# A change to a kernel

A Trainium2 kernel in raw Bass. Each change is traced through the code before it is run; then its result is given, and at the end why.

## The inputs

From the reference program:

~~~python
D_MODEL = 1024
BATCH = 1
SEQ = 2048
DEPTH = 1
DN_HEADS = 4
DN_HEAD_DIM = 128
DN_WIDTH = DN_HEADS * DN_HEAD_DIM
DN_CONV = 5
DN_CHUNK = 64
N_DIR = 2
SWA_Q_HEADS = 8
SWA_KV_HEADS = 2
SWA_HEAD_DIM = 64
SWA_WIDTH = SWA_Q_HEADS * SWA_HEAD_DIM
SWA_KV_WIDTH = SWA_KV_HEADS * SWA_HEAD_DIM
WINDOW = 128
BLOCK = 128
ROPE_THETA = 10000.0
EPS = 1e-6
MIX_WIDTH = DN_WIDTH + SWA_WIDTH
SPLITS = (DN_WIDTH, DN_WIDTH, DN_WIDTH, DN_WIDTH, N_DIR * DN_HEADS, N_DIR * DN_HEADS,
          SWA_WIDTH, SWA_KV_WIDTH, SWA_KV_WIDTH, SWA_WIDTH)
IN_WIDTH = 4 * DN_WIDTH + 2 * N_DIR * DN_HEADS + 2 * SWA_WIDTH + 2 * SWA_KV_WIDTH
CHUNK = 64
N_LEFT_CHUNKS = 8
BAND = (N_LEFT_CHUNKS + 1) * CHUNK
ATT_HEADS = 8
ATT_HEAD_DIM = 64
D_ATT = ATT_HEADS * ATT_HEAD_DIM
D_CONV = D_MODEL // 2
CONV_WIDTH = 3
MAX_REL = 128
N_REL = 2 * MAX_REL + 1
NEG_BIG = -1e30
IN_SIZES = (D_ATT, D_ATT, D_ATT, D_ATT, D_CONV, D_CONV, D_CONV, D_CONV, D_MODEL, D_MODEL)
IN_COLS = sum(IN_SIZES)
def setup_inputs(seed=0):
    out = dict(first_inputs(seed))
    for name, value in second_inputs(seed + 1).items():
        if name != "x":
            out[name + "_2"] = value
    return out
def setup_inputs(seed=0):
    import zlib
    import numpy as np
    out = dict(_drawn_inputs(seed))
    spreads = {}
    factors = {'norm_w': 3.812,
     'dn_out_norm_w': 19.309,
     'swa_q_norm_w': 8.0,
     'swa_k_norm_w': 8.0,
     'swa_sinks': 8.0,
     'rel_bias_2': 64.0,
     'conv_b_2': 64.0,
     'norm_g_2': 8.0,
     'w_att_out_2': 5.694}
    for name, (base, spread) in spreads.items():
        noise = np.random.default_rng([zlib.crc32(name.encode()), seed]).standard_normal(out[name].shape)
        drawn = base * np.exp(spread * noise) if base else spread * noise
        out[name] = __import__('jax').numpy.asarray(drawn.astype(out[name].dtype))
    for name, factor in factors.items():
        out[name] = (out[name] * factor).astype(out[name].dtype)
    return out
~~~

## The kernel

This version passes the check below. Parts that the changes do not touch are left out, as marked.

~~~python
from contextlib import ExitStack
import numpy as np
import concourse.bass as bass
from concourse import mybir
F32 = mybir.dt.float32
F32R = mybir.dt.float32r
I32 = mybir.dt.int32
ALU = mybir.AluOpType
ACT = mybir.ActivationFunctionType
AX_X = mybir.AxisListType.X
P = 128
SEQ = 2048
TILES = SEQ // P
DM = 1024
KT = DM // P
EPS = 1e-6
NCOL = 512
GROUPS = SEQ // NCOL
DN_HEADS = 4
DN_W = DN_HEADS * P
DN_TAPS = 5
DN_TILES = 3 * DN_W // P
GATES = 8
# ... lines 24 to 35 left out
START = 1
# ... lines 37 to 48 left out
    def sb(self, name, shape, dt=F32):
        return self.stack.enter_context(self.nc.sbuf_tensor(f"{self.name}_{name}", shape, dt))
    def ps(self, name, shape):
        return self.stack.enter_context(self.nc.psum_tensor(f"{self.name}_{name}", shape, F32))
    def sem(self, name):
        self.used.append(self.nc.alloc_semaphore(f"{self.name}_{name}"))
        engines = (self.nc.gpsimd, self.nc.scalar, self.nc.vector, self.nc.tensor, self.nc.sync)
        engines[len(self.used) % len(engines)].sem_inc(self.used[-1], START)
        return self.used[-1]
    def sems(self, name, n):
        return [self.sem(f"{name}{i}") for i in range(n)]
def split_products(nc, out, parts, first=True, last=True):
    n = len(parts)
    for i, (ah, al, bh, bl) in enumerate(parts):
        nc.tensor.matmul(out, ah, bh, start=(first and i == 0), stop=False)
        nc.tensor.matmul(out, ah, bl, start=False, stop=False)
        mm = nc.tensor.matmul(out, al, bh, start=False, stop=(last and i == n - 1))
    return mm
def of_pair(j, t):
    return 2 * j + t, t % 2, j + t // 2
def tile_pairs(eng, step, peel=1):
    H = TILES // 2
    with eng.Fori(0, H - peel) as j:
# ... lines 72 to 76 left out
def norm_transpose(nc, name, x, norm_row, consts, hi, lo):
    with Ctx(nc, name) as c:
# ... lines 79 to 85 left out
        w_in = c.sem("w_in")
# ... lines 87 to 94 left out
        hi_ready = c.sems("hi_ready", 4)
        lo_ready = c.sems("lo_ready", 4)
        block = c.stack.enter_context(nc.Block())
        N = TILES // 4
        def pairs(eng, step, first=lambda: None):
            first()
            with eng.Fori(0, N - 1) as j:
                for p in range(2):
                    step(j, p, True)
            for p in range(2):
                step(N - 1, p, p == 0)
# ... lines 106 to 108 left out
        def _(sp):
            for s in S:
                sp.dma_start(xb[s][:], x[s]).then_inc(x_in[s], 16)
                if s == 1:
                    sp.dma_start(wrow[:], norm_row.to_broadcast([P, DM])).then_inc(w_in, 16)
                    sp.dma_start(ident[:], consts[:, C_ID * P:(C_ID + 1) * P]).then_inc(const_in, 16)
            with sp.Fori(0, N - 1) as j:
# ... lines 116 to 120 left out
        def _(act):
            def roots(j, p):
                q = p % 2
                for e, (s, u, at) in enumerate(slots(j, p)):
                    act.wait_ge(x_in[s], 16 * u + 16 + START)
                    act.wait_ge(turned[s], u + START)
                    nc.scalar.activation(xs[s][:], xb[s][:], ACT.Square,
                                         accum_out=stat[q][:, 0, e:e + 1]).then_inc(sumsq[q], 1)
                act.wait_ge(var_ready[q], j + p // 2 + 1 + START)
                nc.scalar.activation(stat[q][:, 2, :], stat[q][:, 1, :], ACT.Sqrt).then_inc(rms_ready[q], 1)
            def step(j, p, more):
                if more:
                    roots(j, p + 1)
                for s, u, at in slots(j, p):
                    act.wait_ge(turned[s], u + 1 + START)
                    nc.scalar.copy(hi[:, :, bass.ds(at, P)], pt[s][:].rearrange("p (k t) -> p k t", k=KT)).then_inc(
                        hi_ready[s], 1)
            pairs(act, step, lambda: roots(0, 0))
        @block.vector
        def _(dve):
            def norms(j, p):
                q = p % 2
                u = j + p // 2
                dve.wait_ge(sumsq[q], 2 * u + 2 + START)
                nc.vector.tensor_scalar(stat[q][:, 1, :], stat[q][:, 0, :], 1.0 / DM, EPS, ALU.mult,
                                        ALU.add).then_inc(var_ready[q], 1)
                dve.wait_ge(rms_ready[q], u + 1 + START)
                nc.vector.reciprocal(stat[q][:, 3, :], stat[q][:, 2, :]).then_inc(rstd_ready[q], 1)
                dve.wait_ge(rstd_ready[q], u + 1 + START)
                for e, (s, u, at) in enumerate(slots(j, p)):
                    nc.vector.scalar_tensor_tensor(out=xs[s][:], in0=xb[s][:], scalar=stat[q][:, 3, e:e + 1],
                                                   in1=wrow[:], op0=ALU.mult, op1=ALU.mult).then_inc(xs_ready[s], 1)
            def step(j, p, more):
                if more:
                    norms(j, p + 1)
                for s, u, at in slots(j, p):
                    dve.wait_ge(hi_ready[s], u + 1 + START)
                    nc.vector.tensor_tensor(lo[:, :, bass.ds(at, P)], pt[s][:].rearrange("p (k t) -> p k t", k=KT),
                                            hi[:, :, bass.ds(at, P)].bitcast(F32), ALU.subtract).then_inc(
                                                lo_ready[s], 1)
            dve.wait_ge(w_in, 16 + START)
            pairs(dve, step, lambda: norms(0, 0))
        @block.tensor
        def _(pe):
            pe.wait_ge(const_in, 16 + START)
            with pe.Fori(0, N) as j:
                for s in S:
                    pe.wait_ge(xs_ready[s], j + 1 + START)
                    pe.wait_ge(lo_ready[s], j + START)
                    for k in range(KT):
                        at = slice(k * P, (k + 1) * P)
                        mm = nc.tensor.transpose(pt[s][:, at], xs[s][:, at], ident[:])
                    mm.then_inc(turned[s], 1)
def weight_tiles(c):
    raw = [c.sb(f"wraw{s}", [P, KT, P]) for s in range(2)]
    whi = [c.sb(f"whi{s}", [P, KT, P], F32R) for s in range(2)]
    wlo = [c.sb(f"wlo{s}", [P, KT, P], F32R) for s in range(2)]
    return raw, whi, wlo
def feature_tile(nc, out, whi, wlo, hi, lo):
    for g in range(GROUPS):
        at = slice(g * NCOL, (g + 1) * NCOL)
        mm = split_products(nc, out[:, at], [(whi[:, k, :], wlo[:, k, :], hi[:, k, at], lo[:, k, at])
                                             for k in range(KT)])
# ... lines 184 to 189 stand in the diff
        pre = [c.sb(f"pre{s}", [P, SEQ + 2 * PAD]) for s in range(2)]
        acc = [c.sb(f"acc{s}", [P, SEQ]) for s in range(2)]
        pp = [c.ps(f"pp{s}", [P, SEQ]) for s in range(2)]
        w_in = c.sems("w_in", 2)
        hi_ready = c.sems("hi_ready", 2)
        lo_ready = c.sems("lo_ready", 2)
        product = c.sems("product", 2)
        copied = c.sems("copied", 2)
        edges = c.sem("edges")
# ... lines 199 to 277 stand in the diff
        whi = c.sb("whi", [P, KT, width], F32R)
        wlo = c.sb("wlo", [P, KT, width], F32R)
        ob = [c.sb(f"ob{s}", [P, width]) for s in range(2)]
        pp = [c.ps(f"pp{s}", [P, NCOL]) for s in range(2)]
        w_in = c.sems("w_in", 4)
        hi_ready = c.sems("hi_ready", 4)
        lo_ready = c.sems("lo_ready", 4)
        product = c.sems("product", 2)
        copied = c.sems("copied", 2)
        stored = c.sems("stored", 2)
        block = c.stack.enter_context(nc.Block())
        H = TILES // 2
        pieces = [slice(a * KT // 4, (a + 1) * KT // 4) for a in range(4)]
        @block.sync
        def _(sp):
            def store(g, t):
                sp.wait_ge(copied[t % 2], g * H + t // 2 + 1 + START)
                sp.dma_start(out[t, :, bass.ds(g * width, width)], ob[t % 2][:]).then_inc(stored[t % 2], 16)
            def step(g, more):
                if more:
                    for a, ks in enumerate(pieces):
                        sp.wait_ge(lo_ready[a], g + 1 + START)
                        sp.dma_start(raw[:, ks, :], w_groups[g + 1][:, ks, :]).then_inc(w_in[a], 16)
                for t in range(TILES):
                    store(g, t)
            for a, ks in enumerate(pieces):
                sp.dma_start(raw[:, ks, :], w_groups[0][:, ks, :]).then_inc(w_in[a], 16)
            if n_groups > 1:
                with sp.Fori(0, n_groups - 1) as g:
                    step(g, True)
            step(n_groups - 1, False)
            for s in range(2):
                sp.wait_ge(stored[s], 16 * H * n_groups + START)
        @block.scalar
        def _(act):
            with act.Fori(0, n_groups) as g:
                for s in range(2):
                    act.wait_ge(product[s], g * H + START)
                for a, ks in enumerate(pieces):
                    act.wait_ge(w_in[a], 16 * g + 16 + START)
                    nc.scalar.copy(whi[:, ks, :], raw[:, ks, :]).then_inc(hi_ready[a], 1)
                for t in range(TILES):
                    s = t % 2
                    act.wait_ge(product[s], g * H + t // 2 + 1 + START)
                    act.wait_ge(stored[s], g * (16 * H) + 16 * (t // 2) + START)
                    nc.scalar.activation(ob[s][:], pp[s][:, 0:width], func).then_inc(copied[s], 1)
        @block.vector
        def _(dve):
            with dve.Fori(0, n_groups) as g:
                for a, ks in enumerate(pieces):
                    dve.wait_ge(hi_ready[a], g + 1 + START)
                    nc.vector.tensor_tensor(wlo[:, ks, :], raw[:, ks, :], whi[:, ks, :].bitcast(F32),
                                            ALU.subtract).then_inc(lo_ready[a], 1)
        @block.tensor
        def _(pe):
            with pe.Fori(0, n_groups) as g:
                for t in range(TILES):
                    s = t % 2
                    at = slice(t * P, (t + 1) * P)
                    pe.wait_ge(copied[s], g * H + t // 2 + START)
                    for a, ks in enumerate(pieces):
                        if t == 0:
                            pe.wait_ge(lo_ready[a], g + 1 + START)
                        mm = split_products(nc, pp[s][:, 0:width],
                                            [(hi[:, k, at], lo[:, k, at], whi[:, k, :], wlo[:, k, :])
                                             for k in range(ks.start, ks.stop)], first=(a == 0), last=(a == 3))
                    mm.then_inc(product[s], 1)
def rows_prepare(nc, w_groups, hi, lo, rows, consts, qkv, pack):
    WR = ROW_GROUP
# ... lines 347 to 350 left out
    with Ctx(nc, "rp") as c:
        S = range(2)
        raw = [c.sb(f"wraw{s}", [P, 2, WR]) for s in S]
        whi = c.sb("whi", [P, KT, WR], F32R)
        wlo = c.sb("wlo", [P, KT, WR], F32R)
# ... lines 356 to 363 left out
        pp = [c.ps(f"pp{s}", [P, NCOL]) for s in S]
# ... lines 365 to 370 left out
        w_in = c.sems("w_in", 2)
        hi_ready = c.sems("hi_ready", 2)
        lo_ready = c.sems("lo_ready", 2)
        product = c.sems("product", 2)
        copied = c.sems("copied", 2)
# ... lines 376 to 395 left out
        def pieces(a):
            return slice(2 * a, 2 * a + 2)
        @block.sync
        def _(sp):
            def load_w(n):
                s = n % 2
                if n >= 2:
                    sp.wait_ge(lo_ready[s], n // 2 + START)
                sp.dma_start(raw[s][:], w_groups[n // 4][:, pieces(n % 4), :]).then_inc(w_in[s], 16)
# ... lines 405 to 422 left out
            def store_rows(u):
                s = u % 2
                g, t = divmod(u, TILES)
                sp.wait_ge(copied[s], u // 2 + 1 + START)
# ... lines 427 to 459 left out
        def _(pe):
# ... lines 461 to 471 left out
            def turn_fm(v):
# ... lines 473 to 475 left out
                for h in S:
                    at = slice(h * P, (h + 1) * P)
# ... lines 478 to 480 left out
            def unit(u, part):
                s = u % 2
                g, t = divmod(u, TILES)
                at = slice(t * P, (t + 1) * P)
                if part == 0:
                    pe.wait_ge(copied[s], u // 2 + START)
                for a in range(2 * part, 2 * part + 2):
                    if t == 0:
                        pe.wait_ge(lo_ready[a % 2], 2 * g + a // 2 + 1 + START)
                    mm = split_products(nc, pp[s][:, 0:WR], [(hi[:, k, at], lo[:, k, at], whi[:, k, :], wlo[:, k, :])
                                                             for k in range(2 * a, 2 * a + 2)],
                                        first=(a == 0), last=(a == 3))
                if part == 1:
                    mm.then_inc(product[s], 1)
            def gram(v):
# ... lines 496 to 499 left out
                for h in S:
                    at = slice(h * P, (h + 1) * P)
# ... lines 502 to 514 left out
        def _(act):
            def split_hi(n):
                s = n % 2
                act.wait_ge(w_in[s], 16 * (n // 2) + 16 + START)
                nc.scalar.copy(whi[:, pieces(n % 4), :], raw[s][:]).then_inc(hi_ready[s], 1)
            def front(v):
# ... lines 521 to 524 left out
                nc.scalar.copy(out[v % 2][:, 2, :], v_p[:, 0:2, :].rearrange("p h t -> p (h t)")).then_inc(v_copied, 1)
# ... lines 526 to 528 left out
            def evict(u):
                s = u % 2
                act.wait_ge(product[s], u // 2 + 1 + START)
                act.wait_ge(rows_stored[s], 16 * (u // 2) + START)
                nc.scalar.copy(ob[s][:], pp[s][:, 0:WR]).then_inc(copied[s], 1)
            split_hi(0)
            split_hi(1)
            front(0)
            split_hi(2)
            root(0)
            split_hi(3)
            for v in range(HALVES):
                s = v % 2
                if v == TILES:
                    evict(v - 1)
                    for n in range(4, 8):
                        split_hi(n)
# ... lines 546 to 553 left out
                nc.scalar.copy(out[s][:, 3:5, :], fm_p[:].rearrange("p (a h) t -> p a (h t)", a=2)).then_inc(fm_copied, 1)
                act.wait_ge(gram_done, v + 1 + START)
                nc.scalar.copy(out[s][:, 6, :], kk_p[:, 0:2, :].rearrange("p h t -> p (h t)")).then_inc(kk_copied, 1)
            evict(UNITS - 1)
        @block.vector
        def _(dve):
            def split_lo(n):
                s = n % 2
                dve.wait_ge(hi_ready[s], n // 2 + 1 + START)
                nc.vector.tensor_tensor(wlo[:, pieces(n % 4), :], raw[s][:], whi[:, pieces(n % 4), :].bitcast(F32),
                                        ALU.subtract).then_inc(lo_ready[s], 1)
            def front(v):
# ... lines 566 to 569 left out
                nc.vector.tensor_scalar(norm[:, 0, :], norm[:, 3, :], EPS, None, ALU.add).then_inc(eps_added, 1)
# ... lines 571 to 582 left out
            split_lo(0)
            split_lo(1)
            front(0)
            split_lo(2)
            split_lo(3)
            dve.wait_ge(const_in, 32 + START)
            for v in range(HALVES):
                s = v % 2
                if v == TILES:
                    for n in range(4, 8):
                        split_lo(n)
# ... lines 594 to 605 left out
def delta_gates(nc, consts, rows, dt_bias, a_log, gates):
    N = TILES * GATES
    with Ctx(nc, "dg") as c:
# ... lines 609 to 625 left out
        sums = c.ps("sums", [P, 2, NCOL])
# ... lines 627 to 630 left out
        stored = c.sem("stored")
# ... lines 632 to 648 left out
        def _(act):
# ... lines 650 to 659 left out
            for d in range(2):
                nc.scalar.activation(pk[:, d, :, GA + G_EREST, :], rest[:, :, 4 * d:4 * d + 4], ACT.Exp)
                act_ins = nc.scalar.activation(
                    pk[:, d, :, GA + G_ETOT, :],
                    sums[:, 1, 0:N].rearrange("p (t g) -> p t g", g=GATES)[:, :, 4 * d:4 * d + 4], ACT.Exp)
                act_ins.then_inc(act_step, 1)
            nc.scalar.copy(pk[:, 0, :, G_CUM, :], cum[:, :, 0:4])
            nc.scalar.copy(pk[:, 1, :, G_CUM, :], cum[:, :, 4:8]).then_inc(act_step, 1)
        @block.vector
        def _(dve):
            bc = [P, TILES, GATES]
            dve.wait_ge(loaded, 80 + START)
            nc.vector.tensor_tensor(x[:], logits[:, :, GATES:2 * GATES], bias[:].unsqueeze(1).to_broadcast(bc),
                                    ALU.add).then_inc(dve_step, 1)
# ... lines 674 to 678 left out
            nc.vector.tensor_scalar(e[:], e[:], 1.0, None, ALU.add).then_inc(dve_step, 1)
            dve.wait_ge(act_step, 4 + START)
            nc.vector.scalar_tensor_tensor(out=soft[:], in0=x[:], scalar=0.0, in1=ln[:], op0=ALU.max,
                                           op1=ALU.add).then_inc(dve_step, 1)
# ... lines 683 to 688 left out
            nc.vector.tensor_copy(cum[:].rearrange("p t g -> p (t g)"), sums[:, 0, 0:N]).then_inc(dve_step, 1)
            dve.wait_ge(dve_step, 8 + START)
            nc.vector.tensor_tensor(rest[:].rearrange("p t g -> p (t g)"), sums[:, 1, 0:N],
                                    cum[:].rearrange("p t g -> p (t g)"), ALU.subtract).then_inc(dve_step, 1)
            dve.wait_ge(act_step, 5 + START)
            for d in range(2):
                at = slice(4 * d, 4 * d + 4)
# ... lines 696 to 701 left out
        def _(pe):
            pe.wait_ge(dve_step, 7 + START)
            cums = sums[:, 0, 0:N].rearrange("p (t g) -> p t g", g=GATES)
            for d in range(2):
                at = slice(4 * d, 4 * d + 4)
                nc.tensor.matmul(cums[:, :, at], tri[:, d, :], g[:, :, at], start=True, stop=True).then_inc(pe_step, 1)
            nc.tensor.matmul(sums[:, 1, 0:N], tri[:, 2, :], g[:].rearrange("p t g -> p (t g)"), start=True,
                             stop=True).then_inc(pe_step, 1)
def delta_scan(nc, consts, z_masks, t1_masks, pack, gates, o):
# ... lines 711 to 716 left out
    at_half = [slice(g * HP, (g + 1) * HP) for g in B]
    cols = [slice(h * P, (h + 1) * P) for h in range(4)]
    with Ctx(nc, "ds") as c:
# ... lines 720 to 778 left out
        stored = c.sems("stored", 2)
# ... lines 780 to 812 left out
            def step(j, b, more):
                i = 2 * j + b
                if more > 2:
                    for d in D:
                        sp.wait_ge(m_done[d], i + 3 + START)
                        load_early(i + 3, d)
                for d in D:
                    sp.wait_ge(o_copied[d], i + 1 + START)
                    sp.dma_start(o[d, tile_of(d, i)], ob[d][:]).then_inc(stored[d], 16)
                    if more > 1:
                        sp.wait_ge(state_done[d], i + 1 + START)
                        load_pack(i + 2, b, d)
# ... lines 825 to 865 left out
            def step(j, b, more):
                i = 2 * j + b
                if more:
                    for d in D:
                        intra(i + 1, j + b, 1 - b, d)
                    for d in D:
                        gate_q(i + 1, 1 - b, d)
                    for d in D:
                        gate_v(i + 1, j + b, 1 - b, d)
                    for d in D:
                        gate_k(i + 1, 1 - b, d)
# ... lines 877 to 889 left out
        def _(dve):
            def lower(i, b, d):
                dve.wait_ge(decay_done[d], i + 1 + START)
                for h in range(4):
                    ins = nc.vector.scalar_tensor_tensor(out=neg_m[d][b][:, h, :], in0=kk[d][:, cols[h]],
# ... lines 895 to 919 left out
            def state_term(i, b, d):
# ... lines 921 to 923 left out
                for h in range(4):
                    ins = nc.vector.scalar_tensor_tensor(
                        out=vd[d][:, h, :], in0=ps[d][:, 2, cols[h]], scalar=gb[d][b][:, G_NBETAE, h:h + 1],
                        in1=vb[d][:, h, :], op0=ALU.mult, op1=ALU.add)
                ins.then_inc(vd_done[d], 1)
            def next_state(i, b, d):
                dve.wait_ge(kv_done[d], i + 1 + START)
                for h in range(4):
                    ins = nc.vector.scalar_tensor_tensor(out=state[d][:, h, :], in0=state[d][:, h, :],
                                                         scalar=gb[d][b][:, G_ETOT, h:h + 1],
                                                         in1=ps[d][:, 2, cols[h]], op0=ALU.mult, op1=ALU.add)
# ... lines 935 to 982 left out
        def _(act):
            def differences(i, d, pair):
# ... lines 985 to 988 left out
                for h in (2 * pair, 2 * pair + 1):
                    ins = nc.scalar.activation(dec[d][:, h, :], ps[d][:, 3, cols[h]], ACT.Abs, scale=-1.0,
# ... lines 991 to 998 left out
            def copy_u1(k, d):
                act.wait_ge(u1_turned[d], k + 1 + START)
                act.wait_ge(uf_copied[d], k + START)
                nc.scalar.copy(u[d][:], ps[d][:, 1, 0:4 * HP].rearrange("p (h t) -> p h t", h=4)).then_inc(
                    u_copied[d], 1)
            def copy_t(k, n, d):
# ... lines 1005 to 1007 left out
                if n == 1:
                    nc.scalar.copy(tt[d][:], turned).then_inc(t_copied[d], 1)
                else:
                    nc.scalar.copy(half(tt[d][rows], LEVELS[n], d), half(turned, LEVELS[n], d)).then_inc(t_copied[d], 1)
# ... lines 1012 to 1019 left out
            def copy_vnew(i, d):
                act.wait_ge(vnew_done[d], i + 1 + START)
                act.wait_ge(o_done[d], i + START)
                nc.scalar.copy(vnew[d][:], heads(ps[d][:, 2, :])).then_inc(vnew_copied[d], 1)
            def copy_o(i, d):
                act.wait_ge(o_done[d], i + 1 + START)
                act.wait_ge(stored[d], 16 * i + START)
                nc.scalar.copy(ob[d][:], ps[d][:, 3, :]).then_inc(o_copied[d], 1)
# ... lines 1028 to 1242 left out
def gates_rope(nc, w_tiles, hi, lo, gate_out, consts, rows, norm_row, cos, sin, out):
# ... lines 1244 to 1249 left out
    with Ctx(nc, "gr") as c:
        S = range(2)
        raw = c.sb("wraw", [P, KT, P])
        whi = [c.sb(f"whi{s}", [P, KT, P], F32R) for s in S]
        wlo = [c.sb(f"wlo{s}", [P, KT, P], F32R) for s in S]
# ... lines 1255 to 1267 left out
        pp = [c.ps(f"pp{s}", [P, NCOL]) for s in S]
        pt = [c.ps(f"pt{s}", [P, 1024]) for s in S]
        const_in = c.sem("const_in")
        w_in = c.sem("w_in")
        hi_ready = c.sems("hi_ready", 2)
        lo_ready = c.sems("lo_ready", 2)
        product = c.sems("product", 2)
        copied = c.sems("copied", 2)
        stored = c.sems("stored", 2)
# ... lines 1277 to 1295 left out
        def _(sp):
# ... lines 1297 to 1310 left out
            def load_w(n):
                sp.dma_start(raw[:], w_tiles[n]).then_inc(w_in, 16)
            def store(u):
                s = u % 2
                sp.wait_ge(copied[s], u // 2 + 1 + START)
                sp.dma_start(gate_out[u // 4, :, (u % 4) * NCOL:(u % 4 + 1) * NCOL], ob[s][:]).then_inc(stored[s], 16)
# ... lines 1317 to 1327 left out
            sp.wait_ge(lo_ready[0], 1 + START)
            load_w(1)
            for p in range(PAIRS):
# ... lines 1331 to 1336 left out
                if p % 2 == 0 and p // 2 + 2 < 4:
                    sp.wait_ge(lo_ready[(p // 2 + 1) % 2], (p // 2 + 1) // 2 + 1 + START)
# ... lines 1339 to 1376 left out
        def _(dve):
            def split_lo(n):
                s = n % 2
                dve.wait_ge(hi_ready[s], n // 2 + 1 + START)
                nc.vector.tensor_tensor(wlo[s][:], raw[:], whi[s][:].bitcast(F32), ALU.subtract).then_inc(lo_ready[s], 1)
# ... lines 1382 to 1391 left out
            def add_eps(p):
# ... lines 1393 to 1395 left out
                nc.vector.tensor_scalar(st[s][:, 1], st[s][:, 0], 1.0 / HD, EPS, ALU.mult, ALU.add).then_inc(
# ... lines 1397 to 1401 left out
            def rotate(t):
# ... lines 1403 to 1416 left out
                nc.vector.tensor_tensor(xc[:], xc[:], xr[s][:], ALU.add).then_inc(added[s], 1)
# ... lines 1418 to 1446 left out
        def _(act):
            def split_hi(n):
                s = n % 2
                act.wait_ge(w_in, 16 * n + 16 + START)
                if n >= 2:
                    for e in S:
                        act.wait_ge(product[e], 2 * (n - 1) + START)
                nc.scalar.copy(whi[s][:], raw[:]).then_inc(hi_ready[s], 1)
            def evict(u):
                s = u % 2
                act.wait_ge(product[s], u // 2 + 1 + START)
                act.wait_ge(stored[s], 16 * (u // 2) + START)
                nc.scalar.activation(ob[s][:], pp[s][:], ACT.Silu).then_inc(copied[s], 1)
# ... lines 1460 to 1468 left out
            def copy_turned(t):
# ... lines 1470 to 1472 left out
                nc.scalar.copy(yt[:].rearrange("p a t -> p (a t)"), pt[s][:, 0:5 * P]).then_inc(turn_copied[s], 1)
# ... lines 1474 to 1499 left out
        def _(pe):
            def unit(u):
# ... lines 1502 to 1504 left out
                if g == 0:
                    pe.wait_ge(lo_ready[n % 2], n // 2 + 1 + START)
                pe.wait_ge(copied[s], u // 2 + START)
                split_products(nc, pp[s][:], [(whi[n % 2][:, k, :], wlo[n % 2][:, k, :], hi[:, k, at], lo[:, k, at])
                                              for k in range(KT)]).then_inc(product[s], 1)
# ... lines 1510 to 1524 left out
def attention(nc, name, consts, load_tile, n_kt, bias_of, bias_shape, load_bias, sink_rows, lanes, shapes, span, out,
# ... lines 1526 to 1531 left out
    G = range(2)
    PAIRS = 4
    with Ctx(nc, name) as c:
# ... lines 1535 to 1578 left out
        stored = c.sems("stored", 2)
# ... lines 1580 to 1705 left out
        def _(dve):
# ... lines 1707 to 1711 left out
            def denominators(now, half):
# ... lines 1713 to 1716 left out
                if sinks:
                    dve.wait_ge(sink_exp[half], t + 1 + START)
                    nc.vector.tensor_tensor(den[s][:, 0, at], den[s][:, 0, at], den[s][:, 2, at], ALU.add).then_inc(
# ... lines 1720 to 1736 left out
            def sink_minus_max(now, half):
# ... lines 1738 to 1741 left out
                nc.vector.tensor_tensor(den[s][:, 1, at], nmx[s][:, at], sink[:, 0, at], ALU.add).then_inc(
# ... lines 1743 to 1783 left out
        def _(act):
# ... lines 1785 to 1795 left out
            def copy_turned(now, m, g):
# ... lines 1797 to 1800 left out
                nc.scalar.copy(prt[m % 2][g][:, 0:n * P], t_ps[:, 0:n * P]).then_inc(pt_copied[g], 1)
# ... lines 1802 to 1806 left out
            def copy_spread(now, half):
                t, u, s, lo, n, b0 = now
                act.wait_ge(spread_done[half], t + 1 + START)
                nc.scalar.copy(rd[half][:], o_ps[half][:, 2:4, :]).then_inc(rd_copied[half], 1)
# ... lines 1811 to 1841 left out
def mix_output(nc, consts, delta_o, norm_row, sw_fm, gate_rows, gate_fm, raw, x, out):
    W = DN_W
    with Ctx(nc, "mo") as c:
# ... lines 1845 to 1847 left out
        whi = c.sb("whi", [P, KT, DM], F32R)
        wlo = c.sb("wlo", [P, KT, DM], F32R)
# ... lines 1850 to 1860 left out
        pp = [c.ps(f"pp{s}", [P, DM]) for s in S]
# ... lines 1862 to 1881 left out
            def step(j, t, follow):
                i, s, u = of_pair(j, t)
                sp.wait_ge(m["added"][s], u + 1 + START)
                sp.dma_start(out[i], xin[s][:]).then_inc(m["stored"][s], 16)
                if follow > 1:
                    sp.wait_ge(m["stored"][s], 16 * u + 16 + START)
                    sp.wait_ge(const_in, 32 + START)
                    load_x(sp, j, t + 2)
# ... lines 1890 to 1899 left out
        def _(pool):
            with pool.Fori(0, H) as j:
                for s in S:
                    pool.wait_ge(m["rows_in"][s], 80 * j + 80 + START)
                    nc.gpsimd.tensor_tensor(of[s][:, 0, :], of[s][:, 0, :], of[s][:, 1, :], ALU.add).then_inc(
# ... lines 1905 to 1910 left out
        def _(dve):
            def rows(j, t):
# ... lines 1913 to 1918 left out
                nc.vector.tensor_scalar(st[s][:, 1, :], st[s][:, 0, :], 1.0 / P, EPS, ALU.mult, ALU.add).then_inc(
# ... lines 1920 to 1933 left out
            def split_lo(j, t):
                i, s, u = of_pair(j, t)
                dve.wait_ge(m["hi_ready"][s], u + 1 + START)
                nc.vector.tensor_tensor(mlo[s][:, 0:4, :], pt[s][:].rearrange("p (k t) -> p k t", k=4),
                                        mhi[s][:, 0:4, :].bitcast(F32), ALU.subtract)
                nc.vector.tensor_tensor(mlo[s][:, 4:8, :], sw[s][:], mhi[s][:, 4:8, :].bitcast(F32),
                                        ALU.subtract).then_inc(m["lo_ready"][s], 1)
            def step(j, t, follow):
                i, s, u = of_pair(j, t)
                if follow > 0:
                    split_lo(j, t + 1)
                if follow > 1:
                    rows(j, t + 2)
                dve.wait_ge(m["product"][s], u + 1 + START)
                dve.wait_ge(m["x_in"][s], 16 * u + 16 + START)
                nc.vector.tensor_tensor(xin[s][:], pp[s][:], xin[s][:], ALU.add).then_inc(m["added"][s], 1)
# ... lines 1950 to 1960 left out
        def _(act):
# ... lines 1962 to 1965 left out
            def split_hi(j, t):
                i, s, u = of_pair(j, t)
                act.wait_ge(m["turned"][s], u + 1 + START)
                act.wait_ge(m["product"][s], u + START)
                nc.scalar.copy(mhi[s][:, 0:4, :], pt[s][:].rearrange("p (k t) -> p k t", k=4))
                act.wait_ge(m["sw_gated"][s], u + 1 + START)
                nc.scalar.copy(mhi[s][:, 4:8, :], sw[s][:]).then_inc(m["hi_ready"][s], 1)
            def step(j, t, follow):
                i, s, u = of_pair(j, t)
                if follow > 0:
                    split_hi(j, t + 1)
                if follow > 2:
                    act.wait_ge(m["lo_ready"][1 - s], u + s + 1 + START)
                    act.wait_ge(const_in, 32 + START)
                    load_rows(act, j, t + 3)
                if follow > 1:
                    root(j, t + 2)
            for a in range(4):
                at = slice(a * KT // 4, (a + 1) * KT // 4)
                nc.scalar.copy(whi[:, at, :], raw[:, at, :]).then_inc(whi_ready[a], 1)
            root(0, 0)
            split_hi(0, 0)
            act.wait_ge(m["lo_ready"][0], 1 + START)
# ... lines 1989 to 1992 left out
        def _(pe):
            def turn(j, t):
                i, s, u = of_pair(j, t)
                pe.wait_ge(m["gated"][s], u + 1 + START)
                pe.wait_ge(m["lo_ready"][s], u + START)
# ... lines 1998 to 2000 left out
            def step(j, t, follow):
                i, s, u = of_pair(j, t)
                if follow > 0:
                    turn(j, t + 1)
                pe.wait_ge(m["lo_ready"][s], u + 1 + START)
                pe.wait_ge(m["added"][s], u + START)
                for a in (0, NCOL):
                    mm = split_products(nc, pp[s][:, a:a + NCOL],
                                        [(mhi[s][:, k, :], mlo[s][:, k, :], whi[:, k, a:a + NCOL],
                                          wlo[:, k, a:a + NCOL]) for k in range(KT)])
                mm.then_inc(m["product"][s], 1)
# ... lines 2012 to 2016 left out
def project_features(nc, name, w_tiles, n_tiles, hi, lo, out, func):
    with Ctx(nc, name) as c:
        raw, whi, wlo = weight_tiles(c)
        S = range(2)
        ob = [c.sb(f"ob{s}", [P, SEQ]) for s in S]
        pp = [c.ps(f"pp{s}", [P, SEQ]) for s in S]
        w_in = c.sems("w_in", 2)
        hi_ready = c.sems("hi_ready", 2)
        lo_ready = c.sems("lo_ready", 2)
        product = c.sems("product", 2)
        copied = c.sems("copied", 2)
        stored = c.sems("stored", 2)
        block = c.stack.enter_context(nc.Block())
        N = n_tiles // 2
        @block.sync
        def _(sp):
            def step(j, more):
                for s in S:
                    if more:
                        sp.wait_ge(lo_ready[s], j + 1 + START)
                        sp.dma_start(raw[s][:], w_tiles[2 * j + (2 + s)]).then_inc(w_in[s], 16)
                for s in S:
                    sp.wait_ge(copied[s], j + 1 + START)
                    sp.dma_start(out[2 * j + s], ob[s][:]).then_inc(stored[s], 16)
# ... lines 2041 to 2048 left out
        def _(act):
            def split_hi(j, s):
                act.wait_ge(w_in[s], 16 * j + 16 + START)
                nc.scalar.copy(whi[s][:], raw[s][:]).then_inc(hi_ready[s], 1)
            def step(j, more):
                for s in S:
                    act.wait_ge(product[s], j + 1 + START)
                    if more:
                        split_hi(j + 1, s)
                    act.wait_ge(stored[s], 16 * j + START)
                    nc.scalar.activation(ob[s][:], pp[s][:], func).then_inc(copied[s], 1)
# ... lines 2060 to 2078 left out
def project_gated_conv(nc, w_tiles, conv_w, hi, lo, out):
    PAD = 2
    with Ctx(nc, "gc") as c:
        raw, whi, wlo = weight_tiles(c)
# ... lines 2083 to 2086 left out
        acc = c.sb("acc", [P, SEQ])
        sz = c.sb("sz", [P, SEQ])
        pp = [c.ps(f"pp{s}", [P, SEQ]) for s in S]
        cw_in = c.sem("cw_in")
        edge = c.sem("edge")
        w_in = c.sems("w_in", 2)
        hi_ready = c.sems("hi_ready", 2)
        lo_ready = c.sems("lo_ready", 2)
        product = c.sems("product", 2)
# ... lines 2096 to 2101 left out
        stored = c.sem("stored")
        block = c.stack.enter_context(nc.Block())
        N = 4
# ... lines 2105 to 2109 left out
            def step(i, more):
                for q in range(4):
                    s = q % 2
                    if more or q < 2:
                        sp.wait_ge(lo_ready[s], 2 * i + q // 2 + 1 + START)
                        sp.wait_ge(cw_in, 16 + START)
                        sp.dma_start(raw[s][:], w_tiles[4 * i + (2 + q)]).then_inc(w_in[s], 16)
                sp.wait_ge(y_done, i + 1 + START)
                sp.dma_start(out[i], acc[:]).then_inc(stored, 16)
# ... lines 2119 to 2123 left out
        def _(act):
            def split_hi(n, s):
                act.wait_ge(w_in[s], 16 * n + 16 + START)
                nc.scalar.copy(whi[s][:], raw[s][:]).then_inc(hi_ready[s], 1)
# ... lines 2128 to 2148 left out
        def _(dve):
            def split_lo(n, s):
                dve.wait_ge(hi_ready[s], n + 1 + START)
                nc.vector.tensor_tensor(wlo[s][:], raw[s][:], whi[s][:].bitcast(F32),
                                        ALU.subtract).then_inc(lo_ready[s], 1)
# ... lines 2154 to 2197 left out
def merge_branches(nc, att_fm, z_fm, yconv, w_att, w_conv, sig, out):
    K4 = 4
    with Ctx(nc, "mb") as c:
        S = range(2)
        G = range(GROUPS)
# ... lines 2203 to 2206 left out
        raw = c.sb("raw", [P, 2 * K4, P])
        whi = [c.sb(f"whi{s}", [P, 2 * K4, P], F32R) for s in S]
        wlo = [c.sb(f"wlo{s}", [P, 2 * K4, P], F32R) for s in S]
# ... lines 2210 to 2221 left out
        w_in = c.sem("w_in")
# ... lines 2223 to 2230 left out
        stored = c.sem("stored")
        block = c.stack.enter_context(nc.Block())
        cols = [slice(g * NCOL, (g + 1) * NCOL) for g in G]
# ... lines 2234 to 2242 left out
            def step(i, more):
                if more:
                    sp.wait_ge(w_lo, i + 1 + START)
                    sp.wait_ge(c_lo, GROUPS + START)
                    load_w(sp, i + 1)
                sp.wait_ge(m_done, i + 1 + START)
                sp.wait_ge(c_lo, GROUPS + START)
                sp.dma_start(out[i], yb[:]).then_inc(stored, 16)
                if more:
                    load_sig(sp, i + 1)
# ... lines 2253 to 2293 left out
            def step(i, s, more):
                if more:
                    split_wlo(i + 1, 1 - s)
                dve.wait_ge(prod_a, i + 1 + START)
                dve.wait_ge(sig_in, 32 * i + 32 + START)
                nc.vector.tensor_tensor(ya[:], pa[:], sg[:, 0, :], ALU.mult).then_inc(a_done, 1)
                dve.wait_ge(prod_c, i + 1 + START)
                dve.wait_ge(stored, 16 * i + START)
                nc.vector.tensor_tensor(yb[:], pc[:], sg[:, 1, :], ALU.mult).then_inc(c_done, 1)
                dve.wait_ge(a_done, i + 1 + START)
                dve.wait_ge(c_done, i + 1 + START)
                nc.vector.tensor_tensor(yb[:], ya[:], yb[:], ALU.add).then_inc(m_done, 1)
# ... lines 2306 to 2341 left out
def final_output(nc, m_fm, w_out, x, norm_row, out):
    with Ctx(nc, "fo") as c:
        S = range(2)
        wrow = c.sb("wrow", [P, DM])
        raw = c.sb("raw", [P, KT, DM])
        whi = c.sb("whi", [P, KT, DM], F32R)
        wlo = c.sb("wlo", [P, KT, DM], F32R)
# ... lines 2349 to 2355 left out
        pp = [c.ps(f"pp{s}", [P, DM]) for s in S]
        const_in = c.sem("const_in")
        w_in = c.sems("w_in", 4)
# ... lines 2359 to 2397 left out
        def _(act):
            def split_hi(j, t):
                i, s, u = of_pair(j, t)
                act.wait_ge(m["m_in"][s], 16 * u + 16 + START)
                act.wait_ge(m["product"][s], u + START)
                nc.scalar.copy(mhi[s][:], mt[s][:]).then_inc(m["hi_ready"][s], 1)
            def step(j, t, follow):
                i, s, u = of_pair(j, t)
                if follow > 0:
                    split_hi(j, t + 1)
                act.wait_ge(m["added"][s], u + 1 + START)
                act.wait_ge(m["stored"][s], 16 * u + START)
                nc.scalar.activation(y[s][:], total[s][:], ACT.Square, accum_out=st[s][:, 0:1]).then_inc(
                    m["squared"][s], 1)
                act.wait_ge(m["eps_added"][s], u + 1 + START)
                nc.scalar.activation(st[s][:, 2:3], st[s][:, 1:2], ACT.Sqrt).then_inc(m["rooted"][s], 1)
# ... lines 2414 to 2420 left out
        def _(dve):
            def split_lo(j, t):
                i, s, u = of_pair(j, t)
                dve.wait_ge(m["hi_ready"][s], u + 1 + START)
                nc.vector.tensor_tensor(mlo[s][:], mt[s][:], mhi[s][:].bitcast(F32),
                                        ALU.subtract).then_inc(m["lo_ready"][s], 1)
# ... lines 2427 to 2451 left out
            def step(j, t, follow):
                i, s, u = of_pair(j, t)
                pe.wait_ge(m["lo_ready"][s], u + 1 + START)
                pe.wait_ge(m["added"][s], u + START)
                for a in (0, NCOL):
                    mm = split_products(nc, pp[s][:, a:a + NCOL],
                                        [(mhi[s][:, k, :], mlo[s][:, k, :], whi[:, k, a:a + NCOL],
                                          wlo[:, k, a:a + NCOL]) for k in range(KT)])
                mm.then_inc(m["product"][s], 1)
# ... lines 2461 to 2473 left out
def build(nc, d, out, scratch, stage=lambda name: True):
# ... lines 2475 to 2483 left out
    if stage("dense1"):
        with nc.sbuf_tensor("h_hi", [P, KT, SEQ], F32R) as hi, nc.sbuf_tensor("h_lo", [P, KT, SEQ], F32R) as lo:
# ... lines 2486 to 2496 left out
    with nc.sbuf_tensor("w_out1", [P, KT, DM], F32) as w_out1:
# ... lines 2498 to 2508 left out
    if stage("dense2"):
        with nc.sbuf_tensor("h2_hi", [P, KT, SEQ], F32R) as hi, nc.sbuf_tensor("h2_lo", [P, KT, SEQ], F32R) as lo:
# ... lines 2511 to 2524 left out
        at = bass.ds(t * P, P)
# ... lines 2526 to 2534 left out
        at = bass.ds(t * P, P)
# ... lines 2536 to 2623 left out
~~~

## The check

Each version is built for the chip and then run in the instruction-level simulator with its race detector on. The run must end, and the outputs must be finite and agree with the reference within bounds. A version can fail by a data race, a semaphore race, a deadlock, NaN or inf, wrong values, a read of memory that it has not written, or a refusal by the build. The simulator fills memory that was never written with NaN and refuses most reads of bytes that still belong to an earlier tile.

## Change 1, to the kernel above

~~~diff
--- before.py
+++ after.py
@@ -184,6 +184,7 @@
     return mm
 def project_conv(nc, w_tiles, conv_w, hi, lo, out):
     PAD = DN_TAPS // 2
+    LAST = DN_TILES - 1
     with Ctx(nc, "pc") as c:
         raw, whi, wlo = weight_tiles(c)
         taps = [c.sb(f"taps{s}", [P, DN_TAPS]) for s in range(2)]
@@ -199,79 +200,102 @@
         tap_done = c.sems("tap_done", 2)
         silu_done = c.sems("silu_done", 2)
         stored = c.sems("stored", 2)
+        piece_product = c.sem("piece_product")
+        piece_copied = c.sem("piece_copied")
+        piece_tap = c.sem("piece_tap")
+        piece_silu = c.sem("piece_silu")
         block = c.stack.enter_context(nc.Block())
-        N = DN_TILES // 2
+        cols = [slice(g * NCOL, (g + 1) * NCOL) for g in range(GROUPS)]
+        ends = [NCOL * (g + 1) - PAD for g in range(GROUPS - 1)] + [SEQ]
+        pieces = [slice(a, b) for a, b in zip([0] + ends[:-1], ends)]
         @block.sync
         def _(sp):
-            def load(j, s):
-                sp.dma_start(raw[s][:], w_tiles[2 * j + s]).then_inc(w_in[s], 16)
-                sp.dma_start(taps[s][:], conv_w[2 * j + s]).then_inc(w_in[s], 16)
-            def step(j, more):
-                for s in range(2):
-                    sp.wait_ge(silu_done[s], j + 1 + START)
-                    sp.dma_start(out[2 * j + s], acc[s][:]).then_inc(stored[s], 16)
-                    if more:
-                        load(j + 1, s)
-            for s in range(2):
-                load(0, s)
-            with sp.Fori(0, N - 1) as j:
-                step(j, True)
-            step(N - 1, False)
-            for s in range(2):
-                sp.wait_ge(stored[s], 16 * N + START)
+            def load(n):
+                s = n % 2
+                sp.dma_start(raw[s][:], w_tiles[n]).then_inc(w_in[s], 16)
+                sp.dma_start(taps[s][:], conv_w[n]).then_inc(w_in[s], 16)
+            for n in range(2):
+                load(n)
+            for n in range(LAST):
+                s = n % 2
+                sp.wait_ge(silu_done[s], n // 2 + 1 + START)
+                sp.dma_start(out[n], acc[s][:]).then_inc(stored[s], 16)
+                if n + 2 <= LAST:
+                    load(n + 2)
+            for g, at in enumerate(pieces):
+                sp.wait_ge(piece_silu, g + 1 + START)
+                sp.dma_start(out[LAST][:, at], acc[LAST % 2][:, at]).then_inc(stored[LAST % 2], 16)
+            sp.wait_ge(stored[0], 16 * (DN_TILES // 2) + START)
+            sp.wait_ge(stored[1], 16 * (DN_TILES // 2 - 1 + GROUPS) + START)
         @block.scalar
         def _(act):
-            def split_hi(j, s):
-                act.wait_ge(w_in[s], 32 * j + 32 + START)
+            def split_hi(n):
+                s = n % 2
+                act.wait_ge(w_in[s], 32 * (n // 2) + 32 + START)
                 nc.scalar.copy(whi[s][:], raw[s][:]).then_inc(hi_ready[s], 1)
-            def step(j, more):
-                for s in range(2):
-                    act.wait_ge(product[s], j + 1 + START)
-                    nc.scalar.copy(pre[s][:, PAD:PAD + SEQ], pp[s][:]).then_inc(copied[s], 1)
-                    act.wait_ge(tap_done[s], j * DN_TAPS + DN_TAPS + START)
-                    nc.scalar.activation(acc[s][:], acc[s][:], ACT.Silu).then_inc(silu_done[s], 1)
-                    if more:
-                        split_hi(j + 1, s)
-            for s in range(2):
-                split_hi(0, s)
-            with act.Fori(0, N - 1) as j:
-                step(j, True)
-            step(N - 1, False)
+            for n in range(2):
+                split_hi(n)
+            for n in range(LAST):
+                s = n % 2
+                act.wait_ge(product[s], n // 2 + 1 + START)
+                if n + 2 <= LAST:
+                    split_hi(n + 2)
+                nc.scalar.copy(pre[s][:, PAD:PAD + SEQ], pp[s][:]).then_inc(copied[s], 1)
+                act.wait_ge(tap_done[s], (n // 2 + 1) * DN_TAPS + START)
+                nc.scalar.activation(acc[s][:], acc[s][:], ACT.Silu).then_inc(silu_done[s], 1)
+            s = LAST % 2
+            for g in range(GROUPS + 1):
+                if g < GROUPS:
+                    act.wait_ge(piece_product, g + 1 + START)
+                    nc.scalar.copy(pre[s][:, PAD + g * NCOL:PAD + (g + 1) * NCOL], pp[s][:, cols[g]]).then_inc(piece_copied, 1)
+                if g > 0:
+                    act.wait_ge(piece_tap, g * DN_TAPS + START)
+                    nc.scalar.activation(acc[s][:, pieces[g - 1]], acc[s][:, pieces[g - 1]], ACT.Silu).then_inc(piece_silu, 1)
         @block.vector
         def _(dve):
-            def split_lo(j, s):
-                dve.wait_ge(hi_ready[s], j + 1 + START)
+            def split_lo(n):
+                s = n % 2
+                dve.wait_ge(hi_ready[s], n // 2 + 1 + START)
                 nc.vector.tensor_tensor(wlo[s][:], raw[s][:], whi[s][:].bitcast(F32),
                                         ALU.subtract).then_inc(lo_ready[s], 1)
-            def step(j, more):
-                for s in range(2):
-                    dve.wait_ge(copied[s], j + 1 + START)
-                    dve.wait_ge(stored[s], 16 * j + START)
-                    nc.vector.tensor_scalar(acc[s][:], pre[s][:, 0:SEQ], taps[s][:, 0:1], None,
-                                            ALU.mult).then_inc(tap_done[s], 1)
-                    for t in range(1, DN_TAPS):
-                        dve.wait_ge(tap_done[s], j * DN_TAPS + t + START)
-                        nc.vector.scalar_tensor_tensor(
-                            out=acc[s][:], in0=pre[s][:, t:t + SEQ], scalar=taps[s][:, t:t + 1],
-                            in1=acc[s][:], op0=ALU.mult, op1=ALU.add).then_inc(tap_done[s], 1)
-                    if more:
-                        split_lo(j + 1, s)
+            def convolve(s, at, sem, base):
+                nc.vector.tensor_scalar(acc[s][:, at], pre[s][:, at], taps[s][:, 0:1], None, ALU.mult).then_inc(sem, 1)
+                for t in range(1, DN_TAPS):
+                    dve.wait_ge(sem, base + t + START)
+                    nc.vector.scalar_tensor_tensor(out=acc[s][:, at], in0=pre[s][:, at.start + t:at.stop + t],
+                                                   scalar=taps[s][:, t:t + 1], in1=acc[s][:, at], op0=ALU.mult,
+                                                   op1=ALU.add).then_inc(sem, 1)
             for s in range(2):
                 nc.vector.memset(pre[s][:, 0:PAD], 0.0).then_inc(edges, 1)
                 nc.vector.memset(pre[s][:, PAD + SEQ:SEQ + 2 * PAD], 0.0).then_inc(edges, 1)
+            for n in range(2):
+                split_lo(n)
             dve.wait_ge(edges, 4 + START)
-            for s in range(2):
-                split_lo(0, s)
-            with dve.Fori(0, N - 1) as j:
-                step(j, True)
-            step(N - 1, False)
+            for n in range(LAST):
+                s = n % 2
+                if n + 2 <= LAST:
+                    split_lo(n + 2)
+                dve.wait_ge(copied[s], n // 2 + 1 + START)
+                dve.wait_ge(stored[s], 16 * (n // 2) + START)
+                convolve(s, slice(0, SEQ), tap_done[s], (n // 2) * DN_TAPS)
+            s = LAST % 2
+            dve.wait_ge(stored[s], 16 * (LAST // 2) + START)
+            for g, at in enumerate(pieces):
+                dve.wait_ge(piece_copied, g + 1 + START)
+                convolve(s, at, piece_tap, g * DN_TAPS)
         @block.tensor
         def _(pe):
-            with pe.Fori(0, N) as j:
-                for s in range(2):
-                    pe.wait_ge(lo_ready[s], j + 1 + START)
-                    pe.wait_ge(copied[s], j + START)
-                    feature_tile(nc, pp[s], whi[s], wlo[s], hi, lo).then_inc(product[s], 1)
+            for n in range(LAST):
+                s = n % 2
+                pe.wait_ge(lo_ready[s], n // 2 + 1 + START)
+                pe.wait_ge(copied[s], n // 2 + START)
+                feature_tile(nc, pp[s], whi[s], wlo[s], hi, lo).then_inc(product[s], 1)
+            s = LAST % 2
+            pe.wait_ge(lo_ready[s], LAST // 2 + 1 + START)
+            pe.wait_ge(copied[s], LAST // 2 + START)
+            for at in cols:
+                split_products(nc, pp[s][:, at], [(whi[s][:, k, :], wlo[s][:, k, :], hi[:, k, at], lo[:, k, at])
+                                                  for k in range(KT)]).then_inc(piece_product, 1)
 def project_rows(nc, name, w_groups, n_groups, width, hi, lo, out, func=ACT.Copy):
     with Ctx(nc, name) as c:
         raw = c.sb("wraw", [P, KT, width])
~~~

### Trace

1. Hunks in order.
 - `LAST = DN_TILES - 1`. `DN_TILES = 3 * DN_W // P` is 3*512/128 = 12, so LAST = 11, in slot s = 1.
 - Four new semaphores: `piece_product`, `piece_copied`, `piece_tap`, `piece_silu`. New slices `cols`, `ends`, `pieces`.
 - sync: pair loops are replaced by an unrolled loop over n = 0..10, then four stores of pieces of tile 11. It touches `raw`, `taps`, `acc`, `out`, `w_in`, `stored`.
 - scalar: `split_hi(n + 2)` moves from after the Silu to before the `pre` copy. Tile 11 goes in pieces.
 - vector: `split_lo(n + 2)` moves from after the taps to before the `copied` wait. `convolve` takes a slice, a semaphore and a base.
 - tensor: tiles 0..10 go through `feature_tile`, and tile 11 increments once per 512-column group.

2. Piece bounds. With PAD = 2, `ends` = [510, 1022, 1534, 2048], so `pieces` = 0:510, 510:1022, 1022:1534, 1534:2048. Tap 4 of piece 0 reads `pre` 4:514. The copy of group 0 writes `pre` 2:514 and the memset wrote 0:2, so piece 0 needs only copy 0. Piece 1 reads up to 1026, and copy 1 writes 514:1026. Piece 3 reads up to 2052, where 2050:2052 is the right-hand memset. Every byte has a writer, and `dve.wait_ge(piece_copied, g + 1 + START)` orders it; the pad bytes are covered by `dve.wait_ge(edges, 4 + START)`.

3. Tile 11's PSUM. Each of the `cols` is 512 fp32 values, which is 2 KiB or one bank, so four groups fill four banks of `pp[1]`. The Trainium skill's PSUM page limits one matmul output to one bank and makes the first matmul of a group clear that bank's bits; `split_products` starts each group with `start`. While scalar copies group g, the tensor engine writes group g + 1 in another bank. No collision arises provided that `pp[1]` starts on a bank boundary; the earlier full-width use with one group per 512 columns has the same bank layout, and each matmul there must already fit one bank.

4. Stored counts. Slot 0 holds tiles 0, 2, ..., 10: six stores, 96, against `16 * (DN_TILES // 2)` = 96. Slot 1 holds 1, 3, 5, 7, 9 and four pieces: 9*16 = 144, against 16*(6 - 1 + 4) = 144. The vector wait before tile 11 is 16*5 = 80, the five earlier slot-1 stores. These counts agree.

5. The refill of `raw` on sync, first trip. Before the loop, `load(0)` and `load(1)` bring `w_in[0]` and `w_in[1]` each to 32 + START. At n = 0, s = 0, sync meets `sp.wait_ge(silu_done[s], n // 2 + 1 + START)`, which is `silu_done[0]` >= 1 + START. Only after it come the store and `load(n + 2)`, that is `load(2)`, which would bring `w_in[0]` to 64 + START.

6. The same trip on scalar. `split_hi(0)` waits for 32 + START and passes; so does `split_hi(1)`. At n = 0 the queue waits `product[0]` >= 1 + START. Then, since 2 <= 11, `split_hi(2)` runs `act.wait_ge(w_in[s], 32 * (n // 2) + 32 + START)` with n = 2: 32*1 + 32 = 64 + START. The copy into `pre[0]` and the Silu with `.then_inc(silu_done[s], 1)` stand behind it in the same stream.

7. Question: can `w_in[0]` reach 64 + START by any other route? Its increments are the two DMAs in `load(n)` for even n. `load(0)` gave 32; `load(2)` is the next and sits behind `silu_done[0]` >= 1 + START. Only the Silu in scalar's loop increments `silu_done[0]`, and for tile 0 it follows `split_hi(2)`. Scalar therefore waits for sync and sync waits for scalar. `START` is 1 on both sides of each comparison and does not loosen either.

8. Could another engine free the cycle? The removed order had `silu_done[s]` incremented first and `split_hi(j + 1, s)` after it, so the load could arrive in between; sync's load point has not moved with it. On vector, `split_lo(0)` and `split_lo(1)` pass, then at n = 0 `split_lo(2)` waits `hi_ready[0]` >= 2 + START, which needs the blocked `split_hi(2)`. Its `convolve` for tile 0 lies behind that. Even without scalar's cycle, vector would hold tile 0's taps until `load(2)`, which itself waits for the Silu that needs those taps.

9. Tensor: tile 0 passes with `lo_ready[0]` >= 1 + START and `copied[0]` >= 0 + START, and tile 1 likewise. At n = 2 it waits `lo_ready[0]` >= 2 + START, never met. All four streams stand still with only tiles 0 and 1 multiplied.

10. Anything met earlier? Up to that point the accesses are loads into `raw` and `taps`, splits of both slots ordered by `w_in` and `hi_ready`, the pad memsets, and two tiles in separate `pp` tensors. Each read has its wait. The operands added on scalar, vector and tensor are slices of existing SBUF and PSUM tensors, of the kinds already used, so no refusal is visible.

11. Remaining steady state, briefly. A middle trip, n = 4, would repeat the pattern: `split_hi(6)` needs 32*3 + 32 = 128 on `w_in[0]`, given only by `load(6)` after `silu_done[0]` >= 3. It is never reached.

12. Weighing. The piece arithmetic, the counts and the bank use close. The cycle between `split_hi(n + 2)` on scalar and `load(n + 2)` behind `silu_done` on sync does not depend on timing and appears at the first trip, before any store of `out`. The forecast is that the run stops in `project_conv` with every engine waiting.

Verdict before the run: it deadlocks (chance of passing: 2 in 100).

### Result

The version deadlocked.

~~~text
DeadlockException: Deadlock detected!
simulate(): machine quiescent with 10 timeline(s) still parked — deadlock:
  Core 0: ACT waits for SP, SP waits for ACT.
  The program has branches, so an instruction said to be still to come may never run.
  Core 0: ACT is stuck at I-500 (TensorCopy, kernel.py:235): pc_w_in0 (Sem100) is 33 and must be >= 65. SP I-442 (DMACopy, kernel.py:215) would add 16, but comes 1 instruction after I-441, where SP is stuck; 9 more instructions would add to it.
  Core 0: SP is stuck at I-441 (DMACopy, kernel.py:222): pc_silu_done0 (Sem113) is 1 and must be >= 2. ACT I-503 (Activation, kernel.py:245) would add 1, but comes 3 instructions after I-500, where ACT is stuck; 5 more instructions would add to it.
  Core 0: PE is stuck at I-970 (EventSemaphore, just before kernel.py:63): pc_lo_ready0 (Sem104) is 2 and must be >= 3. DVE I-590 (TensorTensor, kernel.py:259) would add 1, but DVE is stuck at it; 4 more instructions would add to it.
  Core 0: PL is stuck at I-1962 (EventSemaphore, just before kernel.py:46): barrier_Pool_Activation_PE_DVE_SP_gather (Sem96) is 0 and must be >= 4. ACT I-1953 (Drain, just aft
~~~

## Trying a fix

Steps 5 to 7 found this cycle: ACT I-500 needs `pc_w_in0` 65 and has 33; SP I-441 needs `pc_silu_done0` 2 and has 1. The message is cut after PL. Refilling must precede the Silu wait, gated by `lo_ready`; `taps`, still being read, needs a third slot.

~~~diff
--- before.py
+++ after.py
@@ -188,5 +188,5 @@
     with Ctx(nc, "pc") as c:
         raw, whi, wlo = weight_tiles(c)
-        taps = [c.sb(f"taps{s}", [P, DN_TAPS]) for s in range(2)]
+        taps = [c.sb(f"taps{s}", [P, DN_TAPS]) for s in range(3)]
         pre = [c.sb(f"pre{s}", [P, SEQ + 2 * PAD]) for s in range(2)]
         acc = [c.sb(f"acc{s}", [P, SEQ]) for s in range(2)]
@@ -214,13 +214,14 @@
                 s = n % 2
                 sp.dma_start(raw[s][:], w_tiles[n]).then_inc(w_in[s], 16)
-                sp.dma_start(taps[s][:], conv_w[n]).then_inc(w_in[s], 16)
+                sp.dma_start(taps[n % 3][:], conv_w[n]).then_inc(w_in[s], 16)
             for n in range(2):
                 load(n)
             for n in range(LAST):
                 s = n % 2
+                if n + 2 <= LAST:
+                    sp.wait_ge(lo_ready[s], n // 2 + 1 + START)
+                    load(n + 2)
                 sp.wait_ge(silu_done[s], n // 2 + 1 + START)
                 sp.dma_start(out[n], acc[s][:]).then_inc(stored[s], 16)
-                if n + 2 <= LAST:
-                    load(n + 2)
             for g, at in enumerate(pieces):
                 sp.wait_ge(piece_silu, g + 1 + START)
@@ -259,10 +260,12 @@
                 nc.vector.tensor_tensor(wlo[s][:], raw[s][:], whi[s][:].bitcast(F32),
                                         ALU.subtract).then_inc(lo_ready[s], 1)
-            def convolve(s, at, sem, base):
-                nc.vector.tensor_scalar(acc[s][:, at], pre[s][:, at], taps[s][:, 0:1], None, ALU.mult).then_inc(sem, 1)
+            def convolve(n, at, sem, base):
+                s = n % 2
+                w = taps[n % 3]
+                nc.vector.tensor_scalar(acc[s][:, at], pre[s][:, at], w[:, 0:1], None, ALU.mult).then_inc(sem, 1)
                 for t in range(1, DN_TAPS):
                     dve.wait_ge(sem, base + t + START)
                     nc.vector.scalar_tensor_tensor(out=acc[s][:, at], in0=pre[s][:, at.start + t:at.stop + t],
-                                                   scalar=taps[s][:, t:t + 1], in1=acc[s][:, at], op0=ALU.mult,
+                                                   scalar=w[:, t:t + 1], in1=acc[s][:, at], op0=ALU.mult,
                                                    op1=ALU.add).then_inc(sem, 1)
             for s in range(2):
@@ -278,10 +281,10 @@
                 dve.wait_ge(copied[s], n // 2 + 1 + START)
                 dve.wait_ge(stored[s], 16 * (n // 2) + START)
-                convolve(s, slice(0, SEQ), tap_done[s], (n // 2) * DN_TAPS)
+                convolve(n, slice(0, SEQ), tap_done[s], (n // 2) * DN_TAPS)
             s = LAST % 2
             dve.wait_ge(stored[s], 16 * (LAST // 2) + START)
             for g, at in enumerate(pieces):
                 dve.wait_ge(piece_copied, g + 1 + START)
-                convolve(s, at, piece_tap, g * DN_TAPS)
+                convolve(LAST, at, piece_tap, g * DN_TAPS)
         @block.tensor
         def _(pe):
~~~

`load(2)` now needs only `split_lo(0)`, so `split_hi(2)` can finish before tile 0's Silu. `load(n + 2)` overwrites the taps of tile n - 1, whose Silu sync awaited one trip earlier; `w_in` still gains 32 per tile. The third slot adds five fp32 values per partition. The remaining risk is a second fault in the piecewise tail, which the deadlock kept from running; its counts and ranges agree, so passing is likely. Chance of passing: 88 in 100.

The patched version passed the check.

The run confirms the reordered refill and the third slot together, in the simulator and not on a chip; neither was run alone. The patch cures the cycle and keeps the early splits and the pieces. The cause's "needs a third slot" is too strong: the taps could instead stay behind the Silu with a semaphore of their own. From n = 1, `load(n + 2)` follows sync's wait for tile n - 1's Silu. That takes nothing back from the change, where the load followed tile n's Silu, and it closes no cycle, since on scalar tile n - 1's Silu stands before `split_hi(n + 2)`.

## Why change 1 failed

The rule is that an engine's wait must not depend on an increment that stands behind it in the same stream. It follows from the streams' program order. Before the change, scalar ran `split_hi(j + 1, s)` after the Silu, so the refill that sync held behind `silu_done[s]` could be issued before scalar waited for it.

A chip would hang too: the Trainium skill's debugging page lists an unsatisfiable set of semaphore waits as a cause of hangs (not run).

The trace in hindsight. The forecast before the first run was right, and steps 5 to 7 decided it. Step 9's PE wait is borne out by the message. Step 8's dependency, `split_lo(2)` before tile 0's taps, has the same order in the patched version, but there `load(2)` no longer waits for a Silu. The deadlocked run did not reach the piece arithmetic of steps 2 to 4; the patched version keeps those bounds and `stored` totals, and passes with them.

To carry over. When a prefetch's consumer is moved earlier on one engine, check where the other engine issues the load that feeds it: that load must not wait on an increment that now follows the consumer. Also check whether anything loaded with it, such as `taps`, is still being read at the earlier point.
